# A change to a kernel

A Trainium2 kernel in raw Bass. Each change is traced through the code before it is run; then its result is given, and at the end why.

## The inputs

From the reference program:

~~~python
D_MODEL = 1024
BATCH = 1
SEQ = 512
DEPTH = 2
CTX_LEN = 256
GRID_W = 64
HEAD_DIM = 64
N_MIXERS = 4
GROUP_WIDTH = D_MODEL // N_MIXERS
GROUP_HEADS = GROUP_WIDTH // HEAD_DIM
Q_BLOCK = 128
MLA_NOPE = HEAD_DIM
MLA_ROPE = HEAD_DIM // 2
MLA_V = HEAD_DIM
MLA_KV_RANK = D_MODEL // 8
SWA_KV_HEADS = GROUP_HEADS // 2
SWA_WINDOW = 128
SWA_BLOCK = 128
NA_KH = 8
NA_KW = 16
NA_QB_W = 16
NA_KB_W = NA_QB_W + NA_KW
RET_CHUNK = 128
PEER_HEADS = 8
PEER_NKEYS = 128
PEER_EXPERTS = PEER_NKEYS * PEER_NKEYS
PEER_TOPK = 16
PEER_DKEY = 256
PEER_TOKEN_BLOCK = 128
ADA_CHUNKS = 6
ROPE_BASE = 10000.0
EPS = 1e-6
NEG_INF = -1e30
IN_SPLITS = (
    GROUP_HEADS * (MLA_NOPE + MLA_ROPE),
    MLA_KV_RANK,
    MLA_ROPE,
    GROUP_HEADS * HEAD_DIM,
    SWA_KV_HEADS * HEAD_DIM,
    SWA_KV_HEADS * HEAD_DIM,
    GROUP_WIDTH,
    GROUP_WIDTH,
    GROUP_WIDTH,
    GROUP_WIDTH,
    GROUP_WIDTH,
    GROUP_WIDTH,
    GROUP_WIDTH,
    GROUP_WIDTH,
)
def setup_inputs(seed: int = 0) -> dict:
    key = jax.random.key(seed)
    ks = jax.random.split(key, 26)
    f32 = jnp.float32
    L, D, H = DEPTH, D_MODEL, GROUP_HEADS
    nrm = lambda k, shape, s: jax.random.normal(k, shape, f32) * s
    gain = lambda k, shape: 1.0 + 0.02 * jax.random.normal(k, shape, f32)
    decay0 = jnp.asarray(np.log(2.0 ** (5 + np.arange(H)) - 1.0), f32)
    return {
        "x": nrm(ks[0], (BATCH, SEQ, D), 1.0),
        "c": nrm(ks[1], (BATCH, D), 1.0),
        "ctx": nrm(ks[2], (BATCH, CTX_LEN, D), 1.0),
        "c_ctx": nrm(ks[3], (D,), 1.0),
        "ada_w": nrm(ks[4], (L, D, ADA_CHUNKS * D), 0.5 * D ** -0.5),
        "ada_b": nrm(ks[5], (L, ADA_CHUNKS * D), 0.01),
        "norm_mix_g": gain(ks[6], (L, D)),
        "w_in": nrm(ks[7], (L, D, IN_WIDTH), D ** -0.5),
        "mla_kv_norm_g": gain(ks[8], (L, MLA_KV_RANK)),
        "mla_w_ukv": nrm(ks[9], (L, MLA_KV_RANK, H * (MLA_NOPE + MLA_V)), MLA_KV_RANK ** -0.5),
        "swa_sink": nrm(ks[10], (L, H), 0.5),
        "na_rpb": nrm(ks[11], (L, H, 2 * NA_KH - 1, 2 * NA_KW - 1), 0.1),
        "ret_decay_f": decay0 + nrm(ks[12], (L, H), 0.1),
        "ret_decay_b": decay0 + nrm(ks[13], (L, H), 0.1),
        "ret_gn_f": gain(ks[14], (L, GROUP_WIDTH)),
        "ret_gn_b": gain(ks[15], (L, GROUP_WIDTH)),
        "mix_beta": gain(ks[16], (L, D)),
        "w_out": nrm(ks[17], (L, D, D), D ** -0.5),
        "norm_ffn_g": gain(ks[18], (L, D)),
        "peer_wq": nrm(ks[19], (L, D, PEER_HEADS * PEER_DKEY), D ** -0.5),
        "peer_k1": nrm(ks[20], (L, PEER_NKEYS, PEER_DKEY // 2), (PEER_DKEY // 2) ** -0.5),
        "peer_k2": nrm(ks[21], (L, PEER_NKEYS, PEER_DKEY // 2), (PEER_DKEY // 2) ** -0.5),
        "peer_u": nrm(ks[22], (L, PEER_EXPERTS, D), D ** -0.5),
        "peer_v": nrm(ks[23], (L, PEER_EXPERTS, D), 0.5),
        "final_norm_g": gain(ks[24], (D,)),
    }
def setup_inputs(seed=0):
    import zlib
    import numpy as np
    out = dict(_drawn_inputs(seed))
    spreads = {}
    factors = {'ada_b': 2.798,
     'norm_mix_g': 4.054,
     'mla_kv_norm_g': 8.0,
     'swa_sink': 8.0,
     'na_rpb': 8.0,
     'ret_gn_f': 7.492,
     'ret_gn_b': 7.307,
     'mix_beta': 5.813,
     'norm_ffn_g': 24.704,
     'final_norm_g': 8.216}
    for name, (base, spread) in spreads.items():
        noise = np.random.default_rng([zlib.crc32(name.encode()), seed]).standard_normal(out[name].shape)
        drawn = base * np.exp(spread * noise) if base else spread * noise
        out[name] = jnp.asarray(drawn.astype(out[name].dtype))
    for name, factor in factors.items():
        out[name] = (out[name] * factor).astype(out[name].dtype)
    return out
~~~

## The kernel

This version passes the check below. Parts that the changes do not touch are left out, as marked.

~~~python
from contextlib import ExitStack
import numpy as np
import concourse.bass as bass
from concourse import mybir
F32 = mybir.dt.float32
U32 = mybir.dt.uint32
ALU = mybir.AluOpType
ACT = mybir.ActivationFunctionType
AX = mybir.AxisListType.X
P = 128
D = 1024
KD = D // P
LAYERS = 2
NCTX, NLAT = 256, 512
TILES = (NCTX + NLAT) // P
CT = NCTX // P
TOK = NCTX + NLAT
HEADS, HD = 4, 64
GW = HEADS * HD
MLA_QK = 96
GRID = 64
ROWS = NLAT // GRID
NA_PITCH = 48
IN_WIDTH = 3104
C_QCKV, C_KR, C_SWA, C_NAQK, C_NAV_RQ, C_RKV, C_GATE = 0, 512, 544, 1056, 1568, 2080, 2592
IN_CHUNKS = (C_QCKV, C_SWA, C_NAQK, C_NAV_RQ, C_RKV, C_GATE)
CH = 512
GROUP_K = 4
# ... lines 29 to 32 left out
MOD_ORDER = ("mla", "swa", "na")
MOD_PAIRS = {"mla": (0, 1, 3, 4, 6, 7, 9, 10), "swa": (0, 2, 4, 6, 8, 10), "na": (0, 2, 4, 6, 8, 10)}
MOD_KINDS = {"mla": (0, MOD_FIRST, 8), "swa": (1, 0, 6), "na": (1, 6, 6)}
MOD_MOST = 8
MOD_WIDE = 2 * (MOD_MOST - 1)
PH, NKEYS, TOPK = 8, 128, 16
SLOTS = PH * TOPK
# ... lines 40 to 44 left out
HEADS_UPFRONT = 2
HEAD_PAIRS = TOPK // 2
BLOCKS_A_PAIR = 3
# ... lines 48 to 53 stand in the diff
def col_starts():
    first = np.clip(np.arange(4) * 16 - 8, 0, GRID - 16)
    return [int(v) for v in np.minimum(first, GRID - 32)]
# ... lines 57 to 118 left out
def first_layer_counts():
    c = {}
    for value, names in (
# ... lines 122 to 133 left out
        (16 * 2, "nt rtab gt gt2"),
        (16 * 8, "small"),
# ... lines 136 to 147 stand in the diff
    return c
def ring_at(layer, i, s):
    n = SLOTS * (i + TILES * layer) + s
    return n % UVRING, 16 * (n // UVRING + 1), (n - UVRING) // BATCH + 1
def groups(layer):
    tiles = list(range((0, CT)[layer], TILES))
# ... lines 154 to 158 left out
def keys_at(n_, j):
    return query_done(n_, j) + 2
def scores_at(n_, j):
    return query_done(n_, j) + 5
def chosen_at(h):
# ... lines 164 to 169 stand in the diff
    per = [HEADS * TILES, HEADS * (TILES - CT)]
    return 3 * per[0] * layer + ("mla", "swa", "na").index(kind) * per[layer]
def nb_(which, layer):
    return 2 * TILES * layer + TILES * which
def width(spans):
    return sum(w for _, w in spans)
def build(nc, a, out):
    ctx = ExitStack()
    with ctx:
# ... lines 179 to 181 left out
        def S(name):
            if name not in sems:
                sems[name] = ctx.enter_context(nc.semaphore(name))
            return sems[name]
        xs = sb("xs", [P, TILES, D])
        hT = sb("hT", [P, KD, TOK])
        yT = sb("yT", [P, KD, TOK])
        wring = sb("wring", [P, WRING, GROUP_K, CH])
        ident = sb("ident", [P, P])
# ... lines 191 to 201 left out
        eps = ones[:, 4:5]
        stat = sb("stat", [P, 4, 8])
# ... lines 204 to 206 left out
        ps = ctx.enter_context(nc.psum_tensor("ps", [P, 8, 512], F32))
        def view(at, shape, dt=None):
            n = int(np.prod(shape))
            assert at + n <= X_WORDS, (at, shape)
            v = X[:, at:at + n]
            if dt is not None:
                v = v.bitcast(dt)
            if len(shape) == 2:
                v = v.rearrange("p (a b) -> p a b", b=shape[1])
            elif len(shape) == 3:
                v = v.rearrange("p (a b c) -> p a b c", b=shape[1], c=shape[2])
            elif len(shape) == 4:
                v = v.rearrange("p (a b c d) -> p a b c d", b=shape[1], c=shape[2], d=shape[3])
            return v
        K = 256
# ... lines 222 to 227 left out
        nq = view(42 * K, [2, TOK]); nk = view(48 * K, [2, TOK]); vn = view(54 * K, [9, GW])
# ... lines 229 to 234 left out
        rv = view(18 * K, [TILES, GW]); gate = view(24 * K, [TILES, 2 * GW])
# ... lines 236 to 238 left out
        on = view(87 * K, [3, 2 * GW]); osq = view(93 * K, [2 * GW]); gn = view(40 * K, [2 * GW])
        gates = view(0, [2, D]); hrow = view(62 * K, [2, D]); junk = view(70 * K, [D])
        mrow = view(87 * K, [2, CH]); adab = view(91 * K, [2, CH])
        ptab = sb("ptab", [P, 2 * P + 8])
        pick_wide = view(84 * K, [2, P]); ones_wide = view(85 * K, [P])
        krrow = view(69 * K, [TILES, MLA_QK])
# ... lines 245 to 250 stand in the diff
        i12f = view(86 * K + 64, [2, TOPK]); pos = view(86 * K + 96, [TOPK], U32); pab = view(86 * K + 112, [2, TOPK], U32)
        pabf = view(86 * K + 144, [2, TOPK]); sel = view(86 * K + 176, [2, TOPK]); gs = view(86 * K + 208, [2, PH])
        mod_late = (yT[:, 6, 0:CH], yT[:, 7, 0:CH])
        h2 = yT[:, :, :].rearrange("p a b -> p (a b)").rearrange("p (t d) -> p t d", d=D)
        norm_tables = ((h2[:, 0:4, :], h2[:, 4, :]), (view(44 * K, [4, D]), view(16 * K, [D])))
# ... lines 256 to 266 left out
        def by_columns(g):
            return wring[:, g % WRING, :, :].rearrange("p a b -> p (a b)").rearrange("p (k n) -> p k n", n=CH // 2)
        counts = first_layer_counts()
# ... lines 270 to 275 stand in the diff
        first_out = [0, CT]
        @block.sync
        def _(sp):
            sp.dma_start(cE, a["c"]).then_inc(S("c_in"), 16)
            done, halves = [], [0]
            def send(L, w, col, name, count, split):
                for half in range(2):
                    g = len(done)
                    if g >= WRING:
                        sp.wait_ge(S(done[g - WRING][0]), done[g - WRING][1])
                    w3 = w.rearrange("(k p) n -> p k n", p=P)
                    if split:
                        sp.dma_start(wring[:, g % WRING, :, :], w3[:, half * GROUP_K:(half + 1) * GROUP_K, col:col + CH]).then_inc(S(f"w{g % WRING}"), 16)
                    else:
                        c0 = col + half * CH // 2
                        sp.dma_start(by_columns(g), w3[:, :, c0:c0 + CH // 2]).then_inc(S(f"w{g % WRING}"), 16)
                    if split and half == 0:
                        halves[0] += 1
                        done.append(("w_half", halves[0]))
                    elif split:
                        done.append((name, B(name, L) + count))
                    else:
                        done.append((name, B(name, L) + count - (0 if half else 2)))
            send(0, a["ada_w"][0], 0, "mpp", 1, True)
            sp.dma_start(ident[:, :], a["c_ident"]).then_inc(S("id_in"), 16)
            sp.dma_start(xs[:, 0:CT, :], a["ctx"].rearrange("(t p) d -> p t d", p=P)).then_inc(S("in"), 16)
            sp.dma_start(xs[:, CT:TILES, :], a["x"].rearrange("(t p) d -> p t d", p=P)).then_inc(S("in"), 16)
            sp.dma_start(swam[:, :, :], a["c_swa"].rearrange("p (a b) -> p a b", b=P)).then_inc(S("in"), 16)
            sp.dma_start(ptab[:, :], a["c_pos"]).then_inc(S("in"), 16)
            sp.dma_start(rope16[:, :, :, :, :].rearrange("p a b c d -> p (a b c d)"), a["c_rope16"]).then_inc(S("in"), 16)
            sp.dma_start(rope32[:, :, :, :, :].rearrange("p a b c d -> p (a b c d)"), a["c_rope32"]).then_inc(S("in"), 16)
            sp.dma_start(iota[:, :], a["c_iota"]).then_inc(S("in"), 16)
            for c in range(1, MOD_FIRST):
                send(0, a["ada_w"][0], c * CH, "mpp", c + 1, True)
            for L in range(LAYERS):
# ... lines 311 to 317 stand in the diff
                    after = {1: mod[0:14], 3: mod[14:20]}
                stream += [(a["w_out"][L], c * CH, "op", (c + 1) * made, True) for c in range(2)]
                stream += [(a["peer_wq"][L], c * CH, "fq", 4 * (c + 1), False) for c in range(4)]
                for i, chunk in enumerate(stream):
# ... lines 322 to 330 stand in the diff
            sp.wait_ge(S("out"), 16 * (TILES - CT))
        @block.tensor
        def _(pe):
            wg = [0]
            def take(n=2):
                g = wg[0]
                for i in range(n):
                    pe.wait_ge(S(f"w{(g + i) % WRING}"), 16 * ((g + i) // WRING + 1))
                wg[0] += n
                return g
            def wsl(g, k, c0, c1):
                return wring[:, (g + k // GROUP_K) % WRING, k % GROUP_K, c0:c1]
            def rows_chunk(L, tiles, ready, between=None, ctx_from=0, free=None):
                for half in range(2):
                    g = take(1)
                    order = [(i, kk) for kk in range(GROUP_K) for i in range(len(tiles))]
                    if half:
                        order.sort()
                    for i, kk in order:
                        k, t = half * GROUP_K + kk, tiles[i]
                        if k == 0 and free:
                            free(t)
                        c0 = ctx_from if L == LAST and t < CT else 0
                        m = pe.matmul(ps[:, t, c0:CH], hT_or_y[0][:, k, t * P:(t + 1) * P],
                                      wring[:, g % WRING, kk, c0:CH], start=(k == 0), stop=(k == KD - 1))
                        if k == KD - 1 and t != tiles[-1]:
                            m.then_inc(ready, 1)
                    if half == 0:
                        m.then_inc(S("w_half"), 1)
                        if between:
                            between()
                m.then_inc(ready, 1)
            hT_or_y = [hT]
            for L in range(LAYERS):
# ... lines 365 to 392 left out
                def late_parts(kind, i):
# ... lines 394 to 397 left out
                    for half in range(2):
# ... lines 399 to 402 left out
                        m.then_inc(S("mpp" if half else "w_half"), 1)
                def late_sum(kind):
                    b, n_ = MOD_ORDER.index(kind), len(MOD_PAIRS[kind])
# ... lines 406 to 408 left out
                    pe.matmul(ps[0:2 * MOD_MOST, 6, :], bias_to[0:n_, :], mod_late[1][0:n_, :], start=False, stop=True).then_inc(S("bps"), 1)
                if L:
                    pe.wait_ge(S("layer"), L)
                else:
                    pe.wait_ge(S("silu"), 1)
# ... lines 414 to 420 stand in the diff
                        for k in range(KD):
                            m = pe.transpose(ps[:, 2 * (i % 2) + k // 4, (k % 4) * P:(k % 4 + 1) * P],
                                             rows(i, t)[:, k * P:(k + 1) * P], ident[:, :])
                        m.then_inc(S("n_ht"), 1)
                norm_transposes(0, range(TILES), lambda i, t: hrow[:, i % 2, :])
                pe.wait_ge(S("n_hT"), nb_(0, L) + TILES)
# ... lines 427 to 494 left out
                def attention(kind):
                    ab = att_base(kind, L)
                    items = attention_items(kind, L)
                    N = len(items)
# ... lines 499 to 586 left out
                for b in range(4):
# ... lines 588 to 594 left out
                    m.then_inc(S("c3"), 1)
                pe.wait_ge(S("c3e"), B("c3e", L) + 4)
                for v in range(9):
                    if v >= 2:
                        pe.wait_ge(S("vne"), B("vne", L) + v - 1)
                    first = v * P if v < CT else NCTX + HD * (v - CT)
                    for b in range(2):
                        m = pe.transpose(ps[:, 6 + v % 2, b * P:(b + 1) * P], pr[:, b, first:first + P], ident[:, :])
# ... lines 603 to 611 stand in the diff
                        for b in range(2):
                            m = pe.transpose(ps[:, 6 + t % 2, b * P:(b + 1) * P], rkr[:, t, b * P:(b + 1) * P], ident[:, :])
# ... lines 614 to 620 stand in the diff
                    if t >= lo:
                        pe.wait_ge(S("c5e"), B("c5e", L) + t - lo + 1)
                    for b in range(2):
# ... lines 624 to 712 left out
                def query(group, n_, j, k):
                    c0, N, at = group[0] * P, len(group) * P, later_cols(n_, j)
# ... lines 715 to 725 left out
                def key_scores(group, n_, j):
                    pe.wait_ge(S("fqe"), B("fqe", L) + 2 * PH * n_ + j + 1)
                    if n_ or j >= 2:
                        pe.wait_ge(S("fse"), B("fse", L) + 2 * PH * n_ + j - 1)
# ... lines 730 to 733 left out
                for j in range(2 * HEADS_UPFRONT):
                    for k in range(KD):
                        query(first, 0, j, k)
                    if j == 1:
                        pe.wait_ge(S("nse"), B("nse", L) + 2 * HEADS_UPFRONT)
                    if 1 <= j < 3:
                        key_scores(first, 0, j - 1)
# ... lines 741 to 746 stand in the diff
                        pe.wait_ge(S("evac"), B("evac", L) + i)
                    for q in range(SLOTS // BATCH):
                        s = q * BATCH
                        pe.wait_ge(S("dg"), B("dg", L) + SLOTS // BATCH * i + q + 1)
                        for h in range(2):
                            v0 = uvr[:, ring_at(L, i, s)[0], D + 512 * h:D + 512 * h + 512]
                            v1 = uvr[:, ring_at(L, i, s + 1)[0], D + 512 * h:D + 512 * h + 512]
                            ends = dict(start=(s == 0), stop=(s == SLOTS - 2))
                            pe.matmul(ps[0:HD, h, :], dg(slice(0, HD), s), v0[0:HD], **ends)
                            pe.matmul(ps[HD:P, 2 + h, :], dg(slice(HD, P), s), v0[HD:P], **ends)
# ... lines 757 to 762 stand in the diff
                        if i == 0:
                            for j in range(2 * HEADS_UPFRONT, 2 * PH):
# ... lines 765 to 776 left out
        def _(act):
# ... lines 778 to 780 left out
            def last_squares(t):
                i = t - CT
                act.wait_ge(S("xf"), B("xf", LAST) + (i + 1 if t == TILES - 1 else TILES - 1 - CT))
                nc.scalar.activation(gjunk, xs[:, t, :], ACT.Square, accum_out=stat[:, 0, t:t + 1]).then_inc(S("fsq"), 1)
                act.wait_ge(S("fsq"), i + 1)
                nc.scalar.activation(stat[:, 1, t:t + 1], stat[:, 0, t:t + 1], ACT.Sqrt, scale=1.0 / D, bias=eps[:, 0:1]).then_inc(S("frt"), 1)
            for L in range(LAYERS):
# ... lines 788 to 794 left out
                def load_late_bias(kind):
                    M, c, n_ = MOD_KINDS[kind]
# ... lines 797 to 808 left out
                def late_rows(kind):
                    b = MOD_ORDER.index(kind)
                    M, c, n_ = MOD_KINDS[kind]
                    act.wait_ge(S("mpp"), B("mpp", M) + c + n_)
                    if b:
                        act.wait_ge(S("bst"), 32 * b)
                    nc.scalar.activation(mod_late[0], ps[:, 6, :], ACT.Copy).then_inc(S("bpc"), 1)
                def late_out(kind):
                    b = MOD_ORDER.index(kind)
                    M, c, n_ = MOD_KINDS[kind]
# ... lines 819 to 821 left out
                    nc.scalar.activation(mod_late[0][0:2 * MOD_MOST, :], ps[0:2 * MOD_MOST, 6, :], ACT.Copy).then_inc(S("brow"), 1)
                    act.wait_ge(S("brow"), b + 1)
                    for s in range(2):
# ... lines 825 to 831 stand in the diff
                        act.wait_ge(S("n_sq"), nb_(tag, L) + i + 1)
                        nc.scalar.activation(stat[:, 1, t:t + 1], stat[:, 0, t:t + 1], ACT.Sqrt, scale=1.0 / D, bias=eps[:, 0:1]).then_inc(S("n_rt"), 1)
                def load_tables(M, tag):
                    act.wait_ge(S("bst"), 32 * (3 if M else 1))
                    tabs, gain = norm_tables[tag]
                    for s in range(2):
                        for w, c in ((0, 3 * tag + 1), (1, 3 * tag)):
                            act.dma_start(tabs[:, 2 * s + w, :], mods[M, s:s + 1, c * D:(c + 1) * D].partition_broadcast(P).rearrange("a b c -> a (b c)")).then_inc(S("n_tab"), 16)
                    g = a["norm_ffn_g"] if tag else a["norm_mix_g"]
                    act.dma_start(gain, g[M:M + 1, :].partition_broadcast(P).rearrange("a b c -> a (b c)")).then_inc(S("n_tab"), 16)
                if L == 0:
                    load_bias(0)
                    load_bias(1)
                    act.dma_start(norm_tables[0][1], a["norm_mix_g"][0:1, :].partition_broadcast(P).rearrange("a b c -> a (b c)")).then_inc(S("n_tab"), 16)
# ... lines 846 to 849 left out
                    squares(0, range(TILES))
                    head_rows(2)
# ... lines 852 to 858 stand in the diff
                                             ps[:, b:b + 2, :].rearrange("p a (k q) -> p (a k) q", q=P), ACT.Copy).then_inc(S("n_hT"), 1)
                if L:
# ... lines 861 to 867 left out
                nc.scalar.activation(kr_cols, ps[0:32, 6:8, :].rearrange("p a b -> p (a b)")[:, 0:TOK], ACT.Copy).then_inc(S("krx"), 1)
                act.wait_ge(S("krp"), B("krp", L) + 1)
                act.wait_ge(S("krz"), B("krz", L) + 1)
                nc.scalar.activation(krrow[:, :, HD:MLA_QK], ps[:, 7, TOK - CH:TOK - CH + 6 * 32].rearrange("p (t q) -> p t q", q=32), ACT.Copy).then_inc(S("kre"), 1)
                def q_out(t):
                    act.wait_ge(S("qt"), B("qt", L) + t - lo + 1)
                    nc.scalar.activation(qm[0:MLA_QK, :, t * P:(t + 1) * P],
                                         ps[0:MLA_QK, 6 + t % 2, :].rearrange("p (h q) -> p h q", q=P), ACT.Copy).then_inc(S("qe"), 1)
# ... lines 876 to 909 left out
                def attention(kind):
                    ab = att_base(kind, L)
                    items = attention_items(kind, L)
                    N = len(items)
                    def y_out(p):
# ... lines 915 to 918 left out
                        dst = yT[:, kb, t * P:(t + 1) * P]
                        if kind == "na" and t >= CT:
                            s0 = 2 * (t - CT)
                            dst = yT[:, kb, NCTX:TOK].rearrange("p (r s c) -> p s r c", r=ROWS, c=8)[:, s0:s0 + 2]
                            src = src.rearrange("p (s r c) -> p s r c", s=2, c=8)
                        nc.scalar.activation(dst, src, ACT.Copy, scale=beta[:, kb:kb + 1]).then_inc(S("a_ye"), 1)
                    for i in range(N + 4):
                        if i < N:
# ... lines 927 to 933 left out
                            nc.scalar.activation(pr3[:, i % 3, 0:w], ps[:, 2 * (i % 2):2 * (i % 2) + 2, :].rearrange("p a b -> p (a b)")[:, 0:w],
                                                 ACT.Exp, scale=MLA_SCALE if kind == "mla" else 1.0,
                                                 bias=att[:, 1, c:c + 1], accum_out=att[:, 2, c:c + 1]).then_inc(S("a_exp"), 1)
# ... lines 937 to 952 left out
                for b in range(4):
                    act.wait_ge(S("c2"), B("c2", L) + b + 1)
                    dst, s = (nq, 0.125) if b < 2 else (nk, 1.0)
# ... lines 956 to 959 left out
                for b in range(4):
                    act.wait_ge(S("c3"), B("c3", L) + b + 1)
                    if b < 2:
                        nc.scalar.activation(by_strip(pr[:, b, NCTX:TOK]), ps[:, b, :].rearrange("p (r s c) -> p r s c", r=ROWS, c=8), ACT.Copy)
                        nc.scalar.activation(pr[:, b, 0:NCTX], ps[:, 4 + b, 0:NCTX], ACT.Copy).then_inc(S("c3e"), 1)
                    else:
                        m = nc.scalar.activation(rq[:, b - 2, NCTX:TOK], ps[:, b, :], ACT.Copy)
                        if lo == 0:
                            m = nc.scalar.activation(rq[:, b - 2, 0:NCTX], ps[:, 4 + b, 0:NCTX], ACT.Copy)
                        m.then_inc(S("c3e"), 1)
                for v in range(9):
# ... lines 971 to 978 stand in the diff
                act.wait_ge(S("dabs"), B("dabs", L) + 1)
                nc.scalar.activation(rsm[:, 12:24], rsm[:, 0:12], ACT.Exp, scale=-1.0).then_inc(S("dex"), 1)
                act.wait_ge(S("dex"), B("dex", L) + 1)
                nc.scalar.activation(rsm[:, 24:36], rsm[:, 12:24], ACT.Ln, bias=1.0).then_inc(S("dln"), 1)
                act.wait_ge(S("lg"), B("lg", L) + 1)
                nc.scalar.activation(rsm[:, 56:64], rsm[:, 48:56], ACT.Exp).then_inc(S("kd8"), 1)
                nc.scalar.activation(rsm[:, 0:4], rsm[:, 44:48], ACT.Exp, scale=float(P)).then_inc(S("cd"), 1)
                act.wait_ge(S("rtab"), B("rtab", L) + 32)
                for d in range(2):
                    for h in range(HEADS):
                        c = 36 + 4 * d + h
                        nc.scalar.activation(dt_[:, d, h, :], rtab[:, d, :], ACT.Exp, scale=rsm[:, c:c + 1]).then_inc(S("dt"), 1)
                for b in range(2):
                    for d in range(2):
                        c = 44 + 2 * b + d
                        nc.scalar.activation(qdt[:, b, d, :], ptab[:, d * P:(d + 1) * P], ACT.Exp, scale=rsm[:, c:c + 1]).then_inc(S("qdt"), 1)
                for t in range(TILES):
# ... lines 996 to 1003 stand in the diff
                    if j < len(tiles):
                        act.wait_ge(S("oc"), B("oc", L) + j + 1)
                        if j:
                            act.wait_ge(S("gv"), B("gv", L) + j)
                        nc.scalar.activation(osq, on[:, j % 3, :], ACT.Square).then_inc(S("osq"), 1)
                    if 1 <= j <= len(tiles):
                        act.wait_ge(S("gv"), B("gv", L) + j)
                        nc.scalar.activation(rsm[:, 20:28], rsm[:, 12:20], ACT.Sqrt, scale=1.0 / HD, bias=eps[:, 0:1]).then_inc(S("gr"), 1)
# ... lines 1012 to 1017 left out
                for s in range(2):
                    act.dma_start(gates[:, s, :], mods[L, s:s + 1, 2 * D:3 * D].partition_broadcast(P).rearrange("a b c -> a (b c)")).then_inc(S("gt"), 16)
# ... lines 1020 to 1043 left out
                def load_scores(i, h):
                    n_ = 1 if i >= len(first) else 0
# ... lines 1046 to 1071 left out
                def load_gate(s):
                    act.dma_start(gtab, mods[L, s:s + 1, 5 * D:6 * D].partition_broadcast(P).rearrange("a b (c d) -> a (b c) d", d=NCTX)).then_inc(S("gt2"), 16)
                if L < LAST:
                    load_gate(0)
# ... lines 1076 to 1081 stand in the diff
                        for s in range(q * BATCH, (q + 1) * BATCH):
                            act.wait_ge(S("dot"), B("dot", L) + SLOTS * i + s + 1)
                            nc.scalar.activation(agel[:, s:s + 1], adot[:, s:s + 1], ACT.Gelu).then_inc(S("gel"), 1)
# ... lines 1085 to 1101 left out
                        i_, h = i + (q // HEAD_PAIRS + 2) // PH, (q // HEAD_PAIRS + 2) % PH
                        if q % HEAD_PAIRS == CHOOSE_AT + 2 and 0 < i_ < len(tiles):
                            exp_head(i_, h)
# ... lines 1105 to 1117 stand in the diff
                    nc.scalar.activation(x2[HD:P], ps[0:HD, 2:4, :], ACT.Copy).then_inc(S("fold"), 1)
                for i in range(len(tiles)):
# ... lines 1120 to 1122 left out
        def _(v):
# ... lines 1124 to 1131 left out
            v.tensor_tensor(cT[:, :, MOD_WIDE:MOD_WIDE + 2], cE, cX, ALU.mult).then_inc(S("silu"), 1)
# ... lines 1133 to 1156 left out
            for L in range(LAYERS):
# ... lines 1158 to 1160 left out
                def scale_tables(M, tag):
                    v.wait_ge(S("n_tab"), 16 * 5 * (2 * M + tag) + 16)
                    tabs, gain = norm_tables[tag]
                    for s in range(2):
                        m = v.scalar_tensor_tensor(tabs[:, 2 * s, :], tabs[:, 2 * s, :], 1.0, gain, ALU.add, ALU.mult)
                    m.then_inc(S("n_scale"), 1)
                def norm(tag, tiles, rows, free, some=None):
                    v.wait_ge(S("n_scale"), 2 * L + tag + 1)
                    tabs, gain = norm_tables[tag]
                    for i, t in list(enumerate(tiles))[some or slice(None)]:
                        s = 0 if t < CT else 1
                        r = rows(i, t)
                        v.wait_ge(S("n_rt"), nb_(tag, L) + i + 1)
                        link(v.reciprocal(stat[:, 2, t:t + 1], stat[:, 1, t:t + 1]))
                        if free and i >= 2:
                            v.wait_ge(S("n_ht"), nb_(tag, L) + i - 1)
                        link(v.scalar_tensor_tensor(r, xs[:, t, :], stat[:, 2, t:t + 1], tabs[:, 2 * s, :], ALU.mult, ALU.mult))
# ... lines 1178 to 1184 stand in the diff
                    v.tensor_tensor(tmp[2], x1, sin, ALU.mult)
                    link(v.tensor_tensor(tmp[3], x2, cos, ALU.mult))
                    v.tensor_tensor(x1, tmp[0], tmp[1], ALU.subtract)
                    return v.tensor_tensor(x2, tmp[2], tmp[3], ALU.add)
                v.wait_ge(S("n_hT"), nb_(0, L) + TILES)
# ... lines 1190 to 1195 left out
                for t in range(TILES):
                    v.wait_ge(S("ckr"), B("ckr", L) + t + 1)
                    v.tensor_tensor_reduce(ckjunk, ckv[:, t, :], ckv[:, t, :], 1.0, 0.0, ALU.mult, ALU.add, stat[:, 0, t:t + 1]).then_inc(S("cks"), 1)
# ... lines 1199 to 1221 left out
                def attention(kind):
                    ab = att_base(kind, L)
                    items = attention_items(kind, L)
                    N = len(items)
# ... lines 1226 to 1269 left out
                v.tensor_tensor(rsm[:, 48:56], rsm[:, 36:44], ptab[:, 2 * P:2 * P + 8], ALU.mult).then_inc(S("lg"), 1)
                for i in range(8):
                    d, h = i // 4, i % 4
                    v.wait_ge(S("dt"), B("dt", L) + i + 1)
                    v.tensor_tensor(dt_[:, d, h, :], dt_[:, d, h, :], rtab[:, 2 + d, :], ALU.mult).then_inc(S("dtm"), 1)
                for i in range(4):
                    b, d = i // 2, i % 2
                    v.wait_ge(S("qdt"), B("qdt", L) + i + 1)
                    v.tensor_tensor(qd[:, b, d, lo * P:TOK].rearrange("p (t q) -> p t q", q=P), rq[:, b, lo * P:TOK].rearrange("p (t q) -> p t q", q=P),
# ... lines 1279 to 1286 stand in the diff
                    m.then_inc(S("kd"), 1)
                link(v.memset(st, 0.0))
# ... lines 1289 to 1301 left out
                for j in range(n + 3):
# ... lines 1303 to 1323 left out
                    if j >= 3:
# ... lines 1325 to 1330 left out
                        v.tensor_tensor(o, o, rsm[:, 28:36].unsqueeze(2).to_broadcast([P, 8, HD]), ALU.mult).then_inc(S("rm"), 1)
                    if 2 <= j <= n + 1:
                        q = j - 2
                        v.wait_ge(S("osq"), B("osq", L) + q + 1)
# ... lines 1335 to 1341 stand in the diff
                        s = 0 if t < CT else 1
                        q = c * len(tiles) + i
                        v.tensor_tensor(hrow[:, q % 2, 0:CH], ps[:, t, :], gates[:, s, c * CH:(c + 1) * CH], ALU.mult).then_inc(S("og"), 1)
                        v.wait_ge(S("og"), B("og", L) + q + 1)
                        v.tensor_tensor(xs[:, t, c * CH:(c + 1) * CH], xs[:, t, c * CH:(c + 1) * CH], hrow[:, q % 2, 0:CH], ALU.add).then_inc(S("xo"), 1)
# ... lines 1347 to 1406 left out
                    v.tensor_copy(scn[:, j // 2, j % 2, :], ps[:, 6 + j % 2, 0:P]).then_inc(S("nse"), 1)
# ... lines 1408 to 1423 left out
                NQ = SLOTS // BATCH
                def evacuate(i):
                    v.wait_ge(S("em"), B("em", L) + NQ * (i + 1))
# ... lines 1427 to 1429 left out
                def accumulate(i):
# ... lines 1431 to 1434 left out
                    link(v.tensor_tensor(gjunk, gjunk, h2[:, t, :], ALU.add))
                    g4 = gjunk.rearrange("p (a b) -> p a b", b=NCTX)
                    v.tensor_tensor(g4, g4, gtab, ALU.mult).then_inc(S("xa"), 1)
# ... lines 1438 to 1443 stand in the diff
                    for q in range(NQ):
                        for s_ in range(q * BATCH, (q + 1) * BATCH):
# ... lines 1446 to 1454 left out
                        v.tensor_tensor(adot[:, both], agel[:, both], gstage[:, both], ALU.mult).then_inc(S("wt"), 1)
                        if s_ >= DGRING:
                            v.wait_ge(S("em"), B("em", L) + NQ * i + (s_ - DGRING) // 2 + 1)
                        v.wait_ge(S("wt"), B("wt", L) + NQ * i + q + 1)
# ... lines 1459 to 1483 left out
                        if 0 < i_ < len(tiles) and 0 <= part:
                            if part == 0:
                                v.wait_ge(S(f"sl{h % 2}"), B(f"sl{h % 2}", L) + 16 * (PH // 2 * (i_ - 1) + h // 2 + 1))
# ... lines 1487 to 1489 left out
                                indices(i_, h)
                                head_gates_out(h)
# ... lines 1492 to 1499 stand in the diff
                                last_norm(t_)
                for i, t in enumerate(tiles[:-1]):
# ... lines 1502 to 1505 left out
                v.sem_inc(S("layer"), 1)
            last_norm(TILES - 1)
        @block.gpsimd
        def _(g):
            for L in range(LAYERS):
                n = f"_{L}"
                lo = first_out[L]
                if L:
                    g.wait_ge(S("layer"), L)
# ... lines 1515 to 1576 left out
    L = LAYERS
# ... lines 1578 to 1610 left out
~~~

## The check

Each version is built for the chip and then run in the instruction-level simulator with its race detector on. The run must end, and the outputs must be finite and agree with the reference within bounds. A version can fail by a data race, a semaphore race, a deadlock, NaN or inf, wrong values, a read of memory that it has not written, or a refusal by the build. The simulator fills memory that was never written with NaN and refuses most reads of bytes that still belong to an earlier tile.

## Change 1, to the kernel above

~~~diff
--- before.py
+++ after.py
@@ -48,6 +48,11 @@
 CHOOSE_AT = 5
 REST_PAIRS = 52
 LAST_TABLES_AT = 8
+NEXT_TABLES_AT, NEXT_SCALE_AT = 4, 12
+AHEAD_TILES = TILES - 1
+AHEAD = [("rkv", t) for t in range(AHEAD_TILES)] + [("gate", t) for t in range(CT, AHEAD_TILES)]
+AHEAD_AT = 26
+AHEAD_BLOCKS = 2
 UVRING = 9
 DGRING = 8
 BATCH = 2
@@ -136,12 +141,13 @@
         (TILES - CT, "rope rop2"),
         (CT + 7, "vne vnt"),
         (16 * ADA_CHUNKS // 2, "ms0 ms1 ab0 ab1"),
-        (2 * 16 * PH, "sd0 sd1"),
+        (2 * 16 * PH + 16 * len(AHEAD) // 2, "sd0 sd1"),
         (16 * PH // 2 * (TILES - 1), "sl0 sl1"),
         (TILES * SLOTS, "dot gel"),
         (TILES * SLOTS // BATCH, "em dg wt"),
         (TILES, "fold evac"),
-        (2 * HEADS_UPFRONT, "nq nqe ns nse"),
+        (2 * HEADS_UPFRONT + len(AHEAD), "nq nqe"),
+        (2 * HEADS_UPFRONT, "ns nse"),
     ):
         for name in names.split():
             c[name] = value
@@ -164,6 +170,12 @@
     return scores_at(0, 2 * h + 1) + 2
 def later_cols(n_, j):
     return P if n_ == 0 and j < 2 * HEADS_UPFRONT else 0
+def made_late(layer):
+    return list(range(AHEAD_TILES if layer else 0, TILES))
+def next_norm_at(t):
+    return NEXT_SCALE_AT + 1 + 2 * t
+def ahead_done_at(n):
+    return AHEAD_AT + KD * (n + 1) // AHEAD_BLOCKS
 def rows_early(layer):
     return 3 if groups(layer)[1] else TILES - CT
 def att_base(kind, layer):
@@ -245,6 +257,7 @@
         rsm = sb("rsm", [P, 64])
         uvr = view(0, [UVRING, 2 * D])
         qTb = view(72 * K, [2, NLAT]); stage = view(76 * K, [2, NLAT])
+        nrow = view(72 * K, [2, D]); spill = view(72 * K, [2, CH])
         scn = view(80 * K, [2, 2, NKEYS])
         tk = view(82 * K, [2, NKEYS]); cand = view(83 * K, [TOPK, TOPK]); cand2 = view(84 * K, [TOPK * TOPK])
         oh = view(85 * K, [TOPK, TOPK]); v12 = view(86 * K, [2, TOPK]); i12 = view(86 * K + 32, [2, TOPK], U32)
@@ -270,6 +283,7 @@
         def B(name, layer):
             return counts[name] if layer else 0
         scores_d = nc.dram_tensor("scores", (TILES, P, 2 * PH, NKEYS), F32, kind="Internal").ap()
+        ahead_d = nc.dram_tensor("ahead", (len(AHEAD), P, CH), F32, kind="Internal").ap()
         mods = nc.dram_tensor("mods", (LAYERS, 2, 6 * D), F32, kind="Internal").ap()
         block = ctx.enter_context(nc.Block())
         LAST = LAYERS - 1
@@ -311,7 +325,7 @@
                 made = TILES - first_out[L]
                 stream = [(a["w_in"][L], col, name, count, split) for col, name, count, split in (
                     (C_QCKV, "c0", TILES, True), (C_SWA, "c1", TILES, True), (C_NAQK, "c2", 4, False),
-                    (C_NAV_RQ, "c3", 4, False), (C_RKV, "c4", TILES, True), (C_GATE, "c5", made, True))]
+                    (C_NAV_RQ, "c3", 4, False), (C_RKV, "c4", len(made_late(L)), True), (C_GATE, "c5", made if L == 0 else 1, True))]
                 after = {}
                 if L < LAST:
                     mod = [(M, a["ada_w"][M], c * CH, "mpp", c + 1, True) for M, c in MOD_LATE]
@@ -322,9 +336,20 @@
                     send(L, *chunk)
                     for m in after.get(i, ()):
                         send(*m)
+                    if L and i == 3:
+                        sp.wait_ge(S("sd0"), B("sd0", L))
+                        sp.wait_ge(S("sd1"), B("sd1", L))
+                        sp.wait_ge(S("a_o"), att_base("na", L) // 2)
+                        for dst, n0, n1, c0, c1 in ((rkr[:, 0:AHEAD_TILES, :], 0, AHEAD_TILES, 0, GW),
+                                                    (rv[:, 0:AHEAD_TILES, :], 0, AHEAD_TILES, GW, 2 * GW),
+                                                    (gate[:, CT:AHEAD_TILES, :], AHEAD_TILES, len(AHEAD), 0, 2 * GW)):
+                            sp.dma_start(dst, ahead_d[n0:n1, :, c0:c1].rearrange("t p n -> p t n")).then_inc(S("gt"), 16)
                 lo = first_out[L]
                 for c in range(4 if groups(L)[1] else 0):
                     send(L, a["peer_wq"][L], c * CH, "fq", 2 * PH + 4 * (c + 1), False)
+                if L < LAST:
+                    send(L, a["w_in"][L + 1], C_RKV, "nq", 2 * HEADS_UPFRONT + AHEAD_TILES, True)
+                    send(L, a["w_in"][L + 1], C_GATE, "nq", 2 * HEADS_UPFRONT + len(AHEAD), True)
             for t in range(TILES - CT):
                 sp.wait_ge(S("fin"), t + 1)
                 sp.dma_start(out[t * P:(t + 1) * P, :], xs[:, CT + t, :]).then_inc(S("out"), 16)
@@ -414,7 +439,7 @@
                     head_modulation()
                     pe.wait_ge(S("in"), 16 * 7)
                 def norm_transposes(tag, tiles, rows):
-                    for i, t in enumerate(tiles):
+                    for i, t in list(enumerate(tiles))[AHEAD_TILES if L else 0:]:
                         pe.wait_ge(S("n_h"), nb_(tag, L) + i + 1)
                         if i >= 2:
                             pe.wait_ge(S("n_hT"), nb_(tag, L) + i - 1)
@@ -603,9 +628,11 @@
                     m.then_inc(S("vnt"), 1)
                 pe.wait_ge(S("vne"), B("vne", L) + 9)
                 attention("na")
-                rows_chunk(L, range(TILES), S("c4"))
+                rows_chunk(L, made_late(L), S("c4"))
                 def turn_keys():
-                    pe.wait_ge(S("c4e"), B("c4e", L) + TILES)
+                    if L:
+                        pe.wait_ge(S("gt"), B("gt", L) + 16 * 3)
+                    pe.wait_ge(S("c4e"), B("c4e", L) + len(made_late(L)))
                     for t in range(TILES):
                         if t >= 2:
                             pe.wait_ge(S("rke"), B("rke", L) + t - 1)
@@ -614,7 +641,8 @@
                         m.then_inc(S("rkt"), 1)
                 tiles = list(range(lo, TILES))
                 n = len(tiles)
-                rows_chunk(L, tiles, S("c5"), turn_keys, free=lambda t: pe.wait_ge(S("c4e"), B("c4e", L) + t + 1))
+                late = made_late(L)
+                rows_chunk(L, late, S("c5"), turn_keys, free=lambda t: pe.wait_ge(S("c4e"), B("c4e", L) + t - late[0] + 1))
                 pe.wait_ge(S("rke"), B("rke", L) + TILES)
                 for t in range(TILES):
                     pe.wait_ge(S("kd"), B("kd", L) + t + 1)
@@ -741,6 +769,29 @@
                 for i in range(early, len(tiles)):
                     turn_row(i)
                 pe.wait_ge(S("n_hT"), nb_(1, L) + len(tiles))
+                def next_row(t):
+                    pe.wait_ge(S("n_h"), nb_(0, L + 1) + t + 1)
+                    if t >= 2:
+                        pe.wait_ge(S("n_hT"), nb_(0, L + 1) + t - 1)
+                    for k in range(KD):
+                        m = pe.transpose(ps[:, 4 + 2 * (t % 2) + k // 4, (k % 4) * P:(k % 4 + 1) * P], nrow[:, t % 2, k * P:(k + 1) * P], ident[:, :])
+                    m.then_inc(S("n_ht"), 1)
+                wa = [None]
+                def next_product(n_, k):
+                    kind, t = AHEAD[n_]
+                    if k == 0 and n_ == 0:
+                        pe.wait_ge(S("n_hT"), nb_(0, L + 1) + AHEAD_TILES)
+                    if k == 0 and t == (0 if kind == "rkv" else CT):
+                        wa[0] = take(1)
+                    if k == GROUP_K and t == (0 if kind == "rkv" else CT):
+                        take(1)
+                    if k == 0 and n_ >= 4:
+                        pe.wait_ge(S("nqe"), B("nqe", L) + 2 * HEADS_UPFRONT + n_ - 3)
+                    m = pe.matmul(ps[:, 4 + n_ % 4, :], hT[:, k, t * P:(t + 1) * P], wsl(wa[0], k, 0, CH), start=(k == 0), stop=(k == KD - 1))
+                    if k == GROUP_K - 1 and t == AHEAD_TILES - 1:
+                        m.then_inc(S("w_half"), 1)
+                    if k == KD - 1:
+                        m.then_inc(S("nq"), 1)
                 for i in range(len(tiles)):
                     if i:
                         pe.wait_ge(S("fold"), B("fold", L) + i)
@@ -757,6 +808,13 @@
                             pe.matmul(ps[HD:P, h, :], dg(slice(0, HD), s + 1), v1[0:HD], **ends)
                             m = pe.matmul(ps[0:HD, 2 + h, :], dg(slice(HD, P), s + 1), v1[HD:P], **ends)
                         m.then_inc(S("em"), 1)
+                        if L < LAST and i == len(tiles) - 1:
+                            for t in range(AHEAD_TILES):
+                                if next_norm_at(t) + 2 == q:
+                                    next_row(t)
+                            for b in range(AHEAD_BLOCKS * (q - AHEAD_AT), min(KD * len(AHEAD), AHEAD_BLOCKS * (q - AHEAD_AT + 1))):
+                                if b >= 0:
+                                    next_product(b // KD, b % KD)
                         blocks = KD * 2 * PH
                         if i == 0 and 1 <= q <= 2:
                             key_scores(first, 0, q + 1)
@@ -825,7 +883,10 @@
                         act.dma_start(mods[M, s, c * CH:(c + n_) * CH].rearrange("(c n) -> c n", n=CH), mod_late[0][MOD_MOST * s:MOD_MOST * s + n_, :]).then_inc(S("bst"), 16)
                 def squares(tag, tiles):
                     act.wait_ge(S("silu"), 1)
-                    for i, t in enumerate(tiles):
+                    if L and not tag:
+                        act.wait_ge(S("sd0"), B("sd0", L))
+                        act.wait_ge(S("sd1"), B("sd1", L))
+                    for i, t in list(enumerate(tiles))[AHEAD_TILES if L and not tag else 0:]:
                         if tag:
                             act.wait_ge(S("xo"), B("xo", L) + len(tiles) + i + 1)
                         nc.scalar.activation(junk, xs[:, t, :], ACT.Square, accum_out=stat[:, 0, t:t + 1]).then_inc(S("n_sq"), 1)
@@ -852,7 +913,7 @@
                     head_shift(1)
                     head_rows(3)
                 def norm(tag, tiles):
-                    for i, t in enumerate(tiles):
+                    for i, t in list(enumerate(tiles))[AHEAD_TILES if L else 0:]:
                         act.wait_ge(S("n_ht"), nb_(tag, L) + i + 1)
                         b = 2 * (i % 2)
                         nc.scalar.activation(hT[:, :, t * P:(t + 1) * P],
@@ -971,8 +1032,8 @@
                     act.wait_ge(S("vnt"), B("vnt", L) + v + 1)
                     nc.scalar.activation(vn[:, v, :], ps[:, 6 + v % 2, 0:GW], ACT.Copy).then_inc(S("vne"), 1)
                 attention("na")
-                for t in range(TILES):
-                    act.wait_ge(S("c4"), B("c4", L) + t + 1)
+                for i, t in enumerate(made_late(L)):
+                    act.wait_ge(S("c4"), B("c4", L) + i + 1)
                     nc.scalar.activation(rkr[:, t, :], ps[:, t, 0:GW], ACT.Copy, scale=0.125)
                     nc.scalar.activation(rv[:, t, :], ps[:, t, GW:2 * GW], ACT.Copy).then_inc(S("c4e"), 1)
                 dec = smallw[:, 4:16]
@@ -996,8 +1057,12 @@
                     act.wait_ge(S("rkt"), B("rkt", L) + t + 1)
                     nc.scalar.activation(rk[:, :, t * P:(t + 1) * P], ps[:, 6 + t % 2, 0:2 * P].rearrange("p (b q) -> p b q", q=P), ACT.Copy).then_inc(S("rke"), 1)
                 for i, t in enumerate(tiles):
-                    act.wait_ge(S("c5"), B("c5", L) + i + 1)
-                    nc.scalar.activation(gate[:, t, :], ps[:, t, :], ACT.Silu).then_inc(S("c5e"), 1)
+                    if L and t < AHEAD_TILES:
+                        act.wait_ge(S("gt"), B("gt", L) + 16 * 3)
+                        nc.scalar.activation(gate[:, t, :], gate[:, t, :], ACT.Silu).then_inc(S("c5e"), 1)
+                    else:
+                        act.wait_ge(S("c5"), B("c5", L) + (1 if L else i + 1))
+                        nc.scalar.activation(gate[:, t, :], ps[:, t, :], ACT.Silu).then_inc(S("c5e"), 1)
                 if L < LAST:
                     act.wait_ge(S("bst"), 32 * len(MOD_ORDER))
                 for j in range(len(tiles) + 4):
@@ -1076,6 +1141,18 @@
                 else:
                     load_gate(1)
                     act.dma_start(final_gain, a["final_norm_g"].partition_broadcast(P).rearrange("a b (c d) -> a (b c) d", d=NCTX)).then_inc(S("gt2"), 16)
+                def keep_ahead(n_):
+                    act.wait_ge(S("nq"), B("nq", L) + 2 * HEADS_UPFRONT + n_ + 1)
+                    if n_ >= 2:
+                        act.wait_ge(S(f"sd{n_ % 2}"), B(f"sd{n_ % 2}", L) + 16 * (2 * PH + n_ // 2))
+                    if AHEAD[n_][0] == "rkv":
+                        nc.scalar.activation(spill[:, n_ % 2, 0:GW], ps[:, 4 + n_ % 4, 0:GW], ACT.Copy, scale=0.125)
+                        m = nc.scalar.activation(spill[:, n_ % 2, GW:2 * GW], ps[:, 4 + n_ % 4, GW:2 * GW], ACT.Copy)
+                    else:
+                        m = nc.scalar.activation(spill[:, n_ % 2, :], ps[:, 4 + n_ % 4, :], ACT.Copy)
+                    m.then_inc(S("nqe"), 1)
+                    act.wait_ge(S("nqe"), B("nqe", L) + 2 * HEADS_UPFRONT + n_ + 1)
+                    act.dma_start(ahead_d[n_, :, :], spill[:, n_ % 2, :]).then_inc(S(f"sd{n_ % 2}"), 16)
                 def expert_gelus(i, ahead):
                     with_rest = rest and i == len(first) - 1
                     for q in range(SLOTS // BATCH):
@@ -1105,13 +1182,27 @@
                         if L < LAST and i == CT and q == LAST_TABLES_AT:
                             act.wait_ge(S("xf"), B("xf", L) + CT)
                             load_gate(1)
-                        if not ahead and q == LAST_TABLES_AT:
+                        if not ahead and L == LAST and q == LAST_TABLES_AT:
                             act.wait_ge(S("xf"), B("xf", L) + i)
-                            if L < LAST:
+                            for t in range(CT, TILES - 1):
+                                last_squares(t)
+                        if not ahead and L < LAST:
+                            if q == NEXT_TABLES_AT:
+                                act.wait_ge(S("xf"), B("xf", L) + i)
                                 load_tables(L + 1, 0)
-                            else:
-                                for t in range(CT, TILES - 1):
-                                    last_squares(t)
+                            for t in range(AHEAD_TILES):
+                                if q == NEXT_TABLES_AT + 1 + t:
+                                    nc.scalar.activation(ps[:, 4:6, :].rearrange("p a b -> p (a b)"), xs[:, t, :], ACT.Square, accum_out=stat[:, 0, t:t + 1]).then_inc(S("n_sq"), 1)
+                                    act.wait_ge(S("n_sq"), nb_(0, L + 1) + t + 1)
+                                if q == NEXT_TABLES_AT + 1 + AHEAD_TILES:
+                                    nc.scalar.activation(stat[:, 1, t:t + 1], stat[:, 0, t:t + 1], ACT.Sqrt, scale=1.0 / D, bias=eps[:, 0:1]).then_inc(S("n_rt"), 1)
+                                if q == next_norm_at(t) + 3:
+                                    act.wait_ge(S("n_ht"), nb_(0, L + 1) + t + 1)
+                                    b = 4 + 2 * (t % 2)
+                                    nc.scalar.activation(hT[:, :, t * P:(t + 1) * P], ps[:, b:b + 2, :].rearrange("p a (k q) -> p (a k) q", q=P), ACT.Copy).then_inc(S("n_hT"), 1)
+                            for n_ in range(len(AHEAD)):
+                                if q == ahead_done_at(n_):
+                                    keep_ahead(n_)
                     act.wait_ge(S("em"), B("em", L) + (SLOTS // BATCH) * (i + 1))
                     x2 = h2[:, i + lo, :].rearrange("p (a b) -> p a b", b=CH)
                     nc.scalar.activation(x2[0:HD], ps[HD:P, 0:2, :], ACT.Copy)
@@ -1178,7 +1269,7 @@
                         v.tensor_tensor(r, r, tabs[:, 2 * s + 1, :], ALU.add).then_inc(S("n_h"), 1)
                 if L == 0:
                     v.wait_ge(S("in"), 16 * 7)
-                norm(0, range(TILES), lambda i, t: hrow[:, i % 2, :], True)
+                norm(0, range(TILES), lambda i, t: hrow[:, i % 2, :], True, slice(AHEAD_TILES if L else 0, TILES))
                 def rope(x1, x2, cos, sin, tmp):
                     v.tensor_tensor(tmp[0], x1, cos, ALU.mult)
                     v.tensor_tensor(tmp[1], x2, sin, ALU.mult)
@@ -1279,8 +1370,11 @@
                                     qdt[:, b, d, :].unsqueeze(1).to_broadcast([P, TILES - lo, P]), ALU.mult).then_inc(S("qd"), 1)
                 v.wait_ge(S("kd8"), B("kd8", L) + 1)
                 v.wait_ge(S("rtab"), B("rtab", L) + 32)
+                if L:
+                    v.wait_ge(S("gt"), B("gt", L) + 16 * 3)
                 for t in range(TILES):
-                    v.wait_ge(S("c4e"), B("c4e", L) + t + 1)
+                    if t >= made_late(L)[0]:
+                        v.wait_ge(S("c4e"), B("c4e", L) + t - made_late(L)[0] + 1)
                     for d in range(2):
                         m = v.tensor_tensor(kd[:, t, d, :].rearrange("p (h e) -> p h e", e=HD), rkr[:, t, :].rearrange("p (h e) -> p h e", e=HD),
                                             rsm[:, 56 + 4 * d:60 + 4 * d].unsqueeze(2).to_broadcast([P, HEADS, HD]), ALU.mult)
@@ -1335,7 +1429,7 @@
                         v.reduce_sum(rsm[:, 12:20], osq.rearrange("p (g e) -> p g e", e=HD), AX).then_inc(S("gv"), 1)
                 scale_tables(L, 1)
                 under = 3 - lo
-                v.wait_ge(S("gt"), B("gt", L) + 32)
+                v.wait_ge(S("gt"), B("gt", L) + 32 + (16 * 3 if L else 0))
                 for c in range(2):
                     for i, t in enumerate(tiles):
                         v.wait_ge(S("op"), B("op", L) + c * len(tiles) + i + 1)
@@ -1438,6 +1532,16 @@
                     v.wait_ge(S("xa"), B("xa", L) + i + 1)
                     v.tensor_tensor(xs[:, t, :], xs[:, t, :], gjunk, ALU.add).then_inc(S("xf"), 1)
                     v.wait_ge(S("xf"), B("xf", L) + i + 1)
+                def next_norm(t):
+                    tabs, s = norm_tables[0][0], 0 if t < CT else 1
+                    r = nrow[:, t % 2, :]
+                    v.wait_ge(S("n_scale"), 2 * (L + 1) + 1)
+                    v.wait_ge(S("n_rt"), nb_(0, L + 1) + t + 1)
+                    link(v.reciprocal(stat[:, 2, t:t + 1], stat[:, 1, t:t + 1]))
+                    if t >= 2:
+                        v.wait_ge(S("n_ht"), nb_(0, L + 1) + t - 1)
+                    link(v.scalar_tensor_tensor(r, xs[:, t, :], stat[:, 2, t:t + 1], tabs[:, 2 * s, :], ALU.mult, ALU.mult))
+                    v.tensor_tensor(r, r, tabs[:, 2 * s + 1, :], ALU.add).then_inc(S("n_h"), 1)
                 def tile_body(i, s, ahead, last_one=False):
                     t = i + lo
                     with_rest = rest and i == len(first) - 1
@@ -1492,8 +1596,12 @@
                         i_, h = i + (q // HEAD_PAIRS + 1) // PH, (q // HEAD_PAIRS + 1) % PH
                         if q % HEAD_PAIRS == 0 and 0 < i_ < len(tiles):
                             head_gates_in(i_, h)
-                        if last_one and L < LAST and q == NQ // 2:
-                            scale_tables(L + 1, 0)
+                        if last_one and L < LAST:
+                            if q == NEXT_SCALE_AT:
+                                scale_tables(L + 1, 0)
+                            for t_ in range(AHEAD_TILES):
+                                if q == next_norm_at(t_):
+                                    next_norm(t_)
                         if last_one and L == LAST and q == NQ // 2:
                             v.wait_ge(S("gt2"), B("gt2", L) + 32)
                             for t_ in range(CT, TILES - 1):
~~~

### Trace

1. The diff in order.
- Constants: `AHEAD` has 5 rkv entries (t 0..4) and 3 gate entries (t 2..4), 8 in all. `sd0 sd1` counts go to 2·16·8+64 = 320, `nq nqe` to 12.
- Helpers `made_late`, `next_norm_at`, `ahead_done_at`; views `nrow` (72K..80K), `spill` (72K..76K); DRAM `ahead_d` [8,128,512].
- sync: c4/c5 release counts, three loads in layer 1 on `gt`, two weight chunks at the end of layer 0 on `nq`.
- tensor: `norm_transposes` shortened in layer 1, c4/c5 for tile 5 only, `next_row`, `next_product` on banks 4..7.
- scalar: `squares`, `norm`, c4e, c5e, `keep_ahead`, work in the last tile of layer 0.
- vector: norm slice, kd waits, `gt` total, `next_norm`, earlier `scale_tables`.

2. Schedule of the last tile (layer 0, i=5, NQ=64). Tables load at q=4; squares at q=5..9; square roots at q=10; scaling at q=12; `next_norm` at 13,15,17,19,21; `next_row` at 15..23; the hT copy at 16..24. Products run two blocks per pair from q=26, 64 blocks, ending at q=57. `keep_ahead` runs at 30,34,...,58. All lie below 64, so none is dropped.

3. Could the engines wait in a circle? Pair q runs dot, gelu, `wt`, `dg`, `em`. At q=16 scalar waits `n_ht` 13, from tensor at q=15, which needs `dg` of 15, whose gelus scalar has already issued. At q=30 `keep_ahead(0)` waits `nq` 5; product 0 ends with block 7 at q=29. Product 4 starts with block 32 at q=42 and waits `nqe` 5, made at q=30. At q=58 `keep_ahead(7)` needs block 63, at q=57. On vector, `next_norm(2)` at q=17 waits `n_ht` 13, made at q=15. Each wait points to an earlier pair.

4. `act.wait_ge(S("xf"), B("xf", L) + i)` moves from q=8 to q=4. Would vector have finished `accumulate(4)` by then? If it sat in pair 5..8 of tile 5, scalar at q=4 would block the gelus vector needs. The call sites of `accumulate` are left out, so this stays a risk and not a finding. `accumulate` itself needs the previous tile's `em` and the fold, which scalar issues before q=0.

5. Norm counters. `nb_(0,1)` = 12, and layer 0 makes 6+6 of `n_sq`, `n_rt`, `n_h`, `n_ht`, `n_hT`. The early work takes them to 17, layer 1's tile 5 to 18, which `wait_ge(S("n_hT"), nb_(0, L) + TILES)` asks. `n_scale` 2·1+1 = 3 is the third scaling. `n_tab` asks 16·5·2+16 = 176: 16 for the first gain, then 80 and 80. Scalar `norm` slices without testing the tag. Its printed body uses banks 2·(i%2), matching `norm_transposes(0, ...)`, while tensor's second norm uses `turn_row`; the scalar code for that is left out. No printed call puts tag 1 through `norm`.

6. The tables land in h2 rows 0..3 and the gain in row 4. Is row 4 still read? `xf` ≥ 5 covers accumulations of tiles 0..4; tile 5's fold writes row 5. The same wait makes xs[:, 0..4] final before the squares. The squares write 1024 fp32 words to banks 4 and 5, a legal ScalarE PSUM output. Expert sums stand in banks 0..3. Tensor's next write there, `next_row(0)`, waits `n_h` 13, which follows `n_rt` 13 and hence all five squares. Different banks do not collide, as the Trainium skill's PSUM page states.

7. nrow. Row t%2 is rewritten at t=2 only after `n_ht` 13, so transpose 0 has read it. Tensor's banks 4+2·(t%2) are reused at t=2 after `n_hT` 13, so the copy is out. Product 0 waits `n_hT` 17, which frees banks 4..7 and fills hT columns 0..4. The rest group's queries read hT in tile 1's pairs: the 128 blocks are spread over `REST_PAIRS` 52 pairs. Scalar's hT write follows `n_ht`, raised by tensor after those matmuls, and matmuls complete in program order by the Trainium skill's TensorE page.

8. spill overlays nrow row 0 (72K..76K). Scalar has waited `n_ht` 17 before q=30, so every row was transposed. Slot n%2 is rewritten at n=2 after sd0 ≥ 16·17: sixteen score stores plus store 0. At n=7 sd1 ≥ 16·19 means stores 1, 3, 5 landed. One ahead store per semaphore is in flight, and the copy is awaited through `nqe` before the DMA is issued.

9. The stores can outlive layer 0. junk spans 70K..74K and overlaps spill; does layer 1 overwrite it early? `squares` now waits sd0 and sd1 at 320 before junk is written, which closes this one. gpsimd starts layer 1 on `layer` alone, with no sd wait printed before its left-out transfers; whether any lands in 72K..76K cannot be read from the printed lines.

10. Weight ring. The first halves are released by `w_half`, raised at k=3 with t=4: n=4 and n=7, the last readers. The second halves are released at `nq` 4+5 = 9 and 4+8 = 12, the fifth and eighth products. `take(1)` at k=0 and k=4 of n=0 and n=5 matches four sends, and `wsl(wa[0], k, ...)` picks the second half from k=4. Layer 1's `B("nq",1)` = 12 agrees.

11. Layer 1 loads. Sync sends chunk 3, then waits both sd at 320 and `a_o` ≥ (72+32)/2 = 52, which is 36+16 pairs: mla and swa done. Those need only chunks 0 and 1, so there is no circle. Shapes: [128,5,256] twice and [128,3,512], from rows 0..4 and 5..7 of `ahead_d`. nq, nk and vn stand at 42K..63K, rv and gate at 18K..36K; rkr's place and na's other buffers are left out.

12. `gt` has two producers. Could scalar's gate-row loads satisfy a wait meant for sync's? The base is 32, sync adds 48, and scalar passes `gt` ≥ 80 at the silu of tile 2 before issuing its own 32. Vector's later wait asks 32+32+48 = 112, the full total. Every +48 wait needs all three loads, so no mixture meets it.

13. Readers in layer 1. `turn_keys` waits `gt` and c4e +1; rv's matmuls come later on the same queue. Vector's kd for tiles 0..4 drops its c4e wait. Could it write while na still runs? The preceding `kd8` wait comes from scalar after its c4 evacuation, hence after tensor's na work. c5 waits c4e +(5−5+1) = 1; the gates make four c5e for tiles 2..5, as tensor's t−lo+1 asks.

14. Values. The early keys carry `scale=0.125`, the value half and gates are raw, and silu is applied in place after loading. This equals the former path, each product using k=0..7 in one bank.

15. Weighing: no printed line gives a certain fault. The riskiest new access is the reuse of 72K..76K by `spill` against layer 1's junk, closed by `act.wait_ge(S("sd0"), B("sd0", L))` and its sd1 twin. What remains are unseen sites: a layer 1 gpsimd load over spill (a race), or a late `accumulate` (a deadlock at q=4). The forecast is a pass.

Verdict before the run: it passes the check (chance of passing: 73 in 100).

### Result

The version passed the check. It also gave the right result on a Trainium2 chip.

## Why change 1 passed

A near version failed with a semaphore race:

~~~text
SemaphoreRace: Activation (I-13368) waits for semaphore $117 sd0 >= 288, which can be met by Activation (I-13281) (incremented it to 288) and also by Activation (I-13347) (incremented it to 336): on hardware the wait may pass after either.
~~~

From that version to this one (the hunks that bear on the fault; one other is left out):

~~~diff
--- before.py
+++ after.py
@@ -142,6 +142,5 @@
         (CT + 7, "vne vnt"),
         (16 * ADA_CHUNKS // 2, "ms0 ms1 ab0 ab1"),
-        (2 * 16 * PH + 16 * len(AHEAD), "sd0"),
-        (2 * 16 * PH, "sd1"),
+        (2 * 16 * PH + 16 * len(AHEAD) // 2, "sd0 sd1"),
         (16 * PH // 2 * (TILES - 1), "sl0 sl1"),
         (TILES * SLOTS, "dot gel"),
@@ -259,5 +258,5 @@
         uvr = view(0, [UVRING, 2 * D])
         qTb = view(72 * K, [2, NLAT]); stage = view(76 * K, [2, NLAT])
-        nrow = view(72 * K, [2, D]); spill = view(72 * K, [4, CH])
+        nrow = view(72 * K, [2, D]); spill = view(72 * K, [2, CH])
         scn = view(80 * K, [2, 2, NKEYS])
         tk = view(82 * K, [2, NKEYS]); cand = view(83 * K, [TOPK, TOPK]); cand2 = view(84 * K, [TOPK * TOPK])
@@ -884,4 +884,7 @@
                 def squares(tag, tiles):
                     act.wait_ge(S("silu"), 1)
+                    if L and not tag:
+                        act.wait_ge(S("sd0"), B("sd0", L))
+                        act.wait_ge(S("sd1"), B("sd1", L))
                     for i, t in list(enumerate(tiles))[AHEAD_TILES if L and not tag else 0:]:
                         if tag:
@@ -1141,14 +1144,14 @@
                 def keep_ahead(n_):
                     act.wait_ge(S("nq"), B("nq", L) + 2 * HEADS_UPFRONT + n_ + 1)
-                    if n_ >= 4:
-                        act.wait_ge(S("sd0"), B("sd0", L) + 16 * (2 * PH + n_ - 3))
+                    if n_ >= 2:
+                        act.wait_ge(S(f"sd{n_ % 2}"), B(f"sd{n_ % 2}", L) + 16 * (2 * PH + n_ // 2))
                     if AHEAD[n_][0] == "rkv":
-                        nc.scalar.activation(spill[:, n_ % 4, 0:GW], ps[:, 4 + n_ % 4, 0:GW], ACT.Copy, scale=0.125)
-                        m = nc.scalar.activation(spill[:, n_ % 4, GW:2 * GW], ps[:, 4 + n_ % 4, GW:2 * GW], ACT.Copy)
+                        nc.scalar.activation(spill[:, n_ % 2, 0:GW], ps[:, 4 + n_ % 4, 0:GW], ACT.Copy, scale=0.125)
+                        m = nc.scalar.activation(spill[:, n_ % 2, GW:2 * GW], ps[:, 4 + n_ % 4, GW:2 * GW], ACT.Copy)
                     else:
-                        m = nc.scalar.activation(spill[:, n_ % 4, :], ps[:, 4 + n_ % 4, :], ACT.Copy)
+                        m = nc.scalar.activation(spill[:, n_ % 2, :], ps[:, 4 + n_ % 4, :], ACT.Copy)
                     m.then_inc(S("nqe"), 1)
                     act.wait_ge(S("nqe"), B("nqe", L) + 2 * HEADS_UPFRONT + n_ + 1)
-                    act.dma_start(ahead_d[n_, :, :], spill[:, n_ % 4, :]).then_inc(S("sd0"), 16)
+                    act.dma_start(ahead_d[n_, :, :], spill[:, n_ % 2, :]).then_inc(S(f"sd{n_ % 2}"), 16)
                 def expert_gelus(i, ahead):
                     with_rest = rest and i == len(first) - 1
~~~

The likeliest place to break was the reuse of `spill` slots while DMA stores may still be reading them. In `keep_ahead`, stores 0, 2, 4, 6 use `sd0` and 1, 3, 5, 7 use `sd1`. From n_=2 on, each copy first waits for `16 * (2 * PH + n_ // 2)`: 272, 288, 304 on each semaphore. The two slots match the two semaphores, so an earlier ahead store on a semaphore has landed before the next is issued, and the wait has one meaning.

The near version kept four slots on `sd0` alone. At n_=5 it waited for 16·(16+5−3) = 288. Store 1 brings the count to 288, and store 4, issued just before, brings it to 336 (256+80). These are the two numbers in the message, for I-13281 and I-13347. Several stores, none ordered after another's landing, were in flight on one semaphore, so the count could not name the one that landed.

The rule comes from the message and from the Trainium skill's DMA page: completion is not FIFO per issuing engine, and each slot in flight that is waited for on its own needs its own semaphore.

`squares` also waits for 320 on both before layer 1 writes `junk`, which overlaps `spill`. The near version lacked that wait too, but the only failure its run reports is the `sd0` race, so what leaving out this wait alone does is not shown.

The trace in hindsight. The forecast was right. Step 8 decided it: "One ahead store per semaphore is in flight", with 272 at n=2 and 304 at n=7, both correct on recount; step 9 added the `junk` overlap.

Some steps rested on left-out lines: step 4 on where `accumulate` is called and what it waits for, step 7 on the rest group lying in tile 1's pairs, step 9 on gpsimd's layer 1 transfers, step 11 on the place of `rkr`. The pass settles the deadlock feared at q=4 and the gpsimd race for this run. Step 7 did not ask whether score stores from `stage` had landed before `nrow` row 1 overwrote 76K..80K; the run found no race there.

To carry over. When a change rotates DMA store buffers, check for each reuse wait whether another store counted on the same semaphore can be in flight at that moment without being ordered after the stores that the wait counts; one semaphore per slot, waited on before reissue, removes the doubt.
